# A change to a kernel

A Trainium2 kernel in raw Bass. Each change is traced through the code before it is run; then its result is given, and at the end why.

## The inputs

From the reference program:

~~~python
D_MODEL = 1024
BATCH = 1
SEQ = 512
DEPTH = 1
GRID_W = 64
N_Q_HEADS = 16
N_KV_HEADS = 4
HEAD_DIM = 64
ROPE_THETA = 10000.0
Q_BLOCK = 128
SSD_EXPAND = 2
D_INNER = SSD_EXPAND * D_MODEL
SSD_HEAD_DIM = 64
N_SSD_HEADS = D_INNER // SSD_HEAD_DIM
N_SSD_GROUPS = 4
D_STATE = 128
D_CONV = 5
CHUNK = 128
D_FF = 4 * D_MODEL
EPS = 1e-6
ATTN_Q_DIM = N_Q_HEADS * HEAD_DIM
ATTN_KV_DIM = N_KV_HEADS * HEAD_DIM
CONV_DIM = D_INNER + 2 * N_SSD_GROUPS * D_STATE
D_IN_PROJ = ATTN_Q_DIM + 2 * ATTN_KV_DIM + CONV_DIM + D_INNER + 2 * N_SSD_HEADS + 2 * D_MODEL
DEPTH_2 = 2
N_A = max(1, DEPTH_2 // 2)
N_B = DEPTH_2 - N_A
D_RNN = 1280
RNN_BLOCKS = 10
RNN_BW = D_RNN // RNN_BLOCKS
CONV_WIDTH = 4
LRU_C = 8.0
N_HEADS = 8
QK_NOPE = 128
QK_ROPE = 64
V_DIM = 128
KV_RANK = 256
Q_RANK = 384
ATTN_SCALE = (QK_NOPE + QK_ROPE) ** -0.5
_drawn_inputs = setup_inputs
def setup_inputs(seed=0):
    out = dict(first_inputs(seed))
    for name, value in second_inputs(seed + 1).items():
        if name != "x":
            out[name + "_2"] = value
    return out
def setup_inputs(seed=0):
    import zlib
    import numpy as np
    out = dict(_drawn_inputs(seed))
    spreads = {}
    factors = {'norm1_w': 8.0,
     'norm2_w': 5.822,
     'q_norm_w': 8.0,
     'k_norm_w': 8.0,
     'conv_b': 8.0,
     'ssd_D': 8.0,
     'ssd_norm_w': 8.0,
     'norm_a_2': 4.027,
     'b_rg_2': 8.0,
     'b_ig_2': 8.0,
     'norm_kv_2': 8.0,
     'kv_norm_2': 8.0,
     'norm_b_2': 8.0,
     'q_norm_2': 8.0,
     'final_norm_2': 2.839}
    for name, (base, spread) in spreads.items():
        noise = np.random.default_rng([zlib.crc32(name.encode()), seed]).standard_normal(out[name].shape)
        drawn = base * np.exp(spread * noise) if base else spread * noise
        out[name] = __import__('jax').numpy.asarray(drawn.astype(out[name].dtype))
    for name, factor in factors.items():
        out[name] = (out[name] * factor).astype(out[name].dtype)
    return out
~~~

## The kernel

This version passes the check below. Parts that the changes do not touch are left out, as marked.

~~~python
from contextlib import ExitStack
import concourse.bass as bass
from concourse import mybir
F32 = mybir.dt.float32
F32R = mybir.dt.float32r
BF16 = mybir.dt.bfloat16
ALU = mybir.AluOpType
ACT = mybir.ActivationFunctionType
AX = mybir.AxisListType.X
P = 128
D_MODEL, SEQ = 1024, 512
N_Q, N_KV, HD = 16, 4, 64
D_INNER, N_GROUPS, D_STATE, N_SSD = 2048, 4, 128, 32
D_FF = 4096
D_RNN, RNN_BLOCKS = 1280, 10
N_HEADS, QK_NOPE, QK_ROPE, V_DIM, KV_RANK, Q_RANK = 8, 128, 64, 128, 256, 384
# ... lines 17 to 20 left out
NCH = SEQ // P
PAIRS = D_INNER // P
# ... lines 23 to 27 left out
RT = D_RNN // P
# ... lines 29 to 53 left out
def between(i):
    g, pg = i // PPG, i % PPG
    names = []
    if i + 1 < PAIRS:
        names.append(("xs", i + 1))
    else:
        names.append(("ga", EARLY_IN_SCAN[i][0]))
    if g + 1 < N_GROUPS and pg >= 2:
        names.append(("B" if pg == 2 else "C", g + 1))
    if g:
        names += [("so", g - 1, m) for m in range(pg * KT // PPG, (pg + 1) * KT // PPG)]
    if i + 1 < PAIRS:
        names.append(("z", i + 1))
    names += [("ga", m) for m in EARLY_IN_SCAN.get(i, ())[(i + 1 == PAIRS):]]
    return names
# ... lines 69 to 159 left out
TILES, ORDER, N_SLABS = plan()
# ... lines 161 to 175 left out
CONV_AT = {n: q for q, n in enumerate(CONV)}
NORMS = ([("n1", KT), ("ssd", PAIRS)] + [(name, 1) for name in QK] + [("n2", KT), ("na", KT), ("nkv", KT), ("ckv", CKT), ("cq", CQT), ("fin", KT)])
NORM_AT, STAT_AT, _n = {}, {}, 0
for _j, (_name, _w) in enumerate(NORMS):
# ... lines 180 to 182 left out
ROOT_AT = {name: j for j, name in enumerate(TOKEN_NORMS)}
POOLED = {"ssd": PAIRS - 1, "n2": KT - 2, "na": KT - 1, "nkv": KT - 1, "fin": KT - 2}
POOL_AT, SUM_AT, SQ_USED, _p, _s = {}, {}, [], 0, 0
for _name, _w in NORMS:
    POOL_AT[_name] = _p
    for _k in range(_w):
        if _k < POOLED.get(_name, 0):
            _p += _k > 0
            SQ_USED.append(("pool", max(_p, POOL_AT[_name] + 1)))
        else:
            _s += 1
            SQ_USED.append(("pe", _s))
# ... lines 195 to 199 left out
def slab_of(name):
    return TILES[name][1] // BPS
# ... lines 202 to 207 left out
class Steps:
    def __init__(self, eng, sem):
        self.eng, self.sem, self.n = eng, sem, 0
# ... lines 211 to 213 left out
    def settle(self):
        self.eng.wait_ge(self.sem, self.n)
def build(nc, d):
    with ExitStack() as ctx:
        stack = [ctx]
        def sb(name, shape, dt=F32):
            return stack[-1].enter_context(nc.sbuf_tensor(name, shape, dt))
        def sem(name):
            return ctx.enter_context(nc.semaphore(name))
        class Arena:
            def __enter__(self):
                stack.append(ExitStack())
# ... lines 226 to 237 left out
        tbc = sb("dt_bias_and_A_log", [P, 4 * N_SSD])
# ... lines 239 to 255 left out
        with Arena():
            ga_early = sb("gates_early", [P, N_EARLY, SEQ])
            with Arena():
                piece = [sb(f"ada_piece{b}", [P, ADA_W]) for b in range(ADA_RING)]
                acc = sb("ada_acc", [P, ADA_W])
            with Arena():
# ... lines 262 to 268 stand in the diff
                CB = [sb(n, [P, SEQ]) for n in ("CB_f", "CB_b")]
                prev = sb("states", [P, 2, 3, P])
                xsF = [sb(f"x_feat{b}", [P, SEQ]) for b in range(2)]
                R2 = 2 * N_SSD
# ... lines 273 to 278 stand in the diff
                rope1 = sb("rope1_table", [P, 2, SEQ])
                kHL = [sb(f"k_hi_over_lo{g}", [P, SEQ], F32R) for g in range(N_KV)]
                kH = [sb(f"k_hi{g}", [HD + 1, SEQ], F32R) for g in range(N_KV)]
                qHH = [sb(f"q_hi_twice{b}", [P, SEQ], F32R) for b in range(Q_RING)]
# ... lines 283 to 318 left out
        bank = [ctx.enter_context(nc.psum_tensor(f"bank{i}", [P, SEQ], F32)) for i in range(8)]
        PST = bank[2]
        XT, STF, STB, YP = bank[3:7]
        M, S, OP, DEN = bank[3:5], bank[5:7], bank[7], bank[4]
# ... lines 323 to 340 left out
        hiA, hiB, hiC, hiY, hiK, hiX = (sem(f"hi_{n}") for n in "ABCYKX")
        rdyA, rdyB, rdyC, rdyY, rdyK, rdyX = (sem(f"ready_{n}") for n in "ABCYKX")
        dt_turned = sem("dt_turned")
        sp_x, sp_e = sem("softplus_arg"), sem("softplus_exp")
# ... lines 345 to 350 stand in the diff
                                                                           "CB_psum", "CB_masked"))
        m_ready, ce_ready, st_done, rec_done = sem("M_ready"), sem("CE_ready"), sem("states_psum"), sem("states_run")
        y_done, y_ev, yz_ready = sem("y_psum"), sem("y_out"), sem("y_gated")
        k_ready, q_ready, fills = sem("k_ready"), sem("q_ready"), sem("fills")
# ... lines 355 to 389 left out
        def _(sp):
# ... lines 391 to 401 left out
            whole = (N_SLABS - RAW_RING + 1) // RAW_RING * RAW_RING
# ... lines 403 to 407 left out
            for s in range(whole, N_SLABS):
# ... lines 409 to 415 left out
        def _(pool):
            def fill_attention():
                parts = [(vv[:, :, :, HD:HD + 1], 1.0)]
                parts += [(r32(kH[g][HD:HD + 1, :]), 1.0) for g in range(N_KV)]
                for n, (part, value) in enumerate(parts):
                    nc.gpsimd.memset(part, value).then_inc(fills, 1)
                    pool.wait_ge(fills, n + 1)
            def add_square(norm, k):
# ... lines 424 to 433 left out
                nc.gpsimd.tensor_tensor(sq_sum[:, :], first[:, :], sq[n % 2][:, :], ALU.add).then_inc(sq_added, 1)
            squares = {}
            for i in range(1, PAIRS - 1):
                squares.setdefault(slab_of((between(i + 1) or [("so", N_GROUPS - 1, 0)])[0]) + 4, []).append(("ssd", i))
            for norm, kind in (("n2", "wo"), ("na", "m2"), ("nkv", "oa"), ("fin", "ob")):
                for m in range(1, POOLED[norm]):
                    tile = (kind, FQ - 1, m) if kind == "m2" else (kind, 1, m) if kind == "oa" else (kind, m)
                    squares.setdefault(min((TILES[tile][1] + TILES[tile][2] - 1) // BPS + RING, N_SLABS), []).append((norm, m))
            def add_probs(h):
# ... lines 443 to 445 left out
                nc.gpsimd.tensor_tensor(den_sum[:, P:SEQ], PT2[:, 0, P:SEQ], PT2[:, 1, P:SEQ], ALU.add).then_inc(den_added, 1)
                for c in range(2, NCH):
                    pool.wait_ge(exp2, NCH * h + c + 1)
                    pool.wait_ge(den_added, (NCH - 1) * h + c - 1)
                    nc.gpsimd.tensor_tensor(den_sum[:, c * P:SEQ], den_sum[:, c * P:SEQ], PT2[:, c, c * P:SEQ], ALU.add)\
                        .then_inc(den_added, 1)
            heads = {}
            for h in range(N_HEADS):
                last = ("gh", h + 2) if 0 < h < N_HEADS - 2 else ("qn", min(h + 1, N_HEADS - 1))
                at = (TILES[last][1] + TILES[last][2] - 1) // BPS + (1 if h + 2 < N_HEADS else RAW_RING)
                heads.setdefault(min(at, N_SLABS), []).append(h)
            def rotate(name):
                j = QK_AT[name]
                pool.wait_ge(s_rope, 16)
                pool.wait_ge(swapped, j + 1)
                if j:
# ... lines 462 to 467 stand in the diff
            def low(n, done):
                b = n % RING
                pool.wait_ge(hi_done, done)
# ... lines 471 to 480 stand in the diff
                    add_probs(h)
                if s == fill_at:
                    pool.wait_ge(lo_done, s)
                    pool.wait_ge(rdyB, PAIRS)
# ... lines 485 to 493 left out
            for norm, k in squares.get(N_SLABS, ()):
                add_square(norm, k)
        @block.scalar
        def _(act):
# ... lines 498 to 500 left out
            def hi_upto(s):
                while state["hi"] <= min(s, N_SLABS - 1):
                    n = state["hi"]
                    act.wait_ge(w_in[n % RAW_RING], 16 * (n // RAW_RING + 1))
                    if n >= RING:
                        act.wait_ge(gemm_done, LAST_TILE.get(n - RING, 0) + 1)
                    A(whi[n % RING][:, :], raw[n % RAW_RING][:, :], ACT.Copy).then_inc(hi_done, 1)
                    state["hi"] += 1
            def tile_in(name):
                hi_upto(slab_of(name) + AHEAD)
                wait_tile(act, name)
            def square(norm, k, src, scale=1.0):
# ... lines 513 to 516 left out
                A(sq[n % 2][:, :], src, ACT.Square, scale=scale).then_inc(sq_ready, 1)
            def root(norm, scale):
                act.wait_ge(stat_mm, SUM_AT[norm])
                A(by_token(norm), PST[:, 0:NCH], ACT.Sqrt, bias=eps, scale=scale).then_inc(std_ready, 1)
            def keep_rows(norm, out):
                act.wait_ge(rows_ready, ROOT_AT[norm] + 1)
                A(out[:, :], PST[:, :], ACT.Copy).then_inc(rows_kept, 1)
            act.wait_ge(s_in, 64)
            act.wait_ge(vec_prep, 1)
            A(cth, col("c", 0, KT), ACT.Tanh, scale=0.5).then_inc(c_th, 1)
# ... lines 527 to 531 left out
            for k in range(KT):
                act.wait_ge(nfull, k + 1)
                A(aH[:, k, :], t[k % 2][:, :], ACT.Identity, bias=modc[:, k:k + 1]).then_inc(hiA, 1)
# ... lines 535 to 541 left out
            def gate_early(name):
                tile_in(name)
                inc_evac(A(ga_early[:, name[1], :], gb(name)[:, :], ACT.Tanh, scale=0.5), name)
            def z_act(i):
# ... lines 546 to 548 left out
                A(zth[i % 2], gb(("z", i))[:, :], ACT.Tanh, scale=0.5).then_inc(z_th, 1)
            tile_in(("dt",))
            inc_evac(A(dtF, gb(("dt",))[0:R2, :], ACT.Copy), ("dt",))
            act.wait_ge(sp_x, 1)
            A(dtw[:, :, :], dtw[:, :, :], ACT.Exp).then_inc(sp_e, 1)
            A(tbc[:, R2:2 * R2], tbc[:, R2:2 * R2], ACT.Exp).then_inc(sp_e, 1)
            act.wait_ge(lam_e, 1)
# ... lines 556 to 561 stand in the diff
            act.wait_ge(cs_sb, 1)
            act.dma_start(d["cs"], csF).then_inc(cs_dram, 16)
            conv_act(("C", 0))
            act.wait_ge(tot_e, 1)
            A(wS[:, :, :], dtw[:, :, :], ACT.Exp).then_inc(wdec, 1)
            def load_cs(i):
                src = d["cs"].rearrange("(d h) n -> d h n", d=2)[:, 2 * i:2 * i + 2, :]
                act.dma_start(csB[:, :, :].rearrange("p (d h) n -> p d h n", d=2),
                              src.partition_broadcast(P)).then_inc(csb_in, 16)
# ... lines 571 to 574 left out
            for i in range(PAIRS):
                g = i // PPG
                if i % PPG == 0:
                    act.wait_ge(bt_done, g + 1)
                    A(BT[:, :, :], STB[:, :], ACT.Copy).then_inc(bt_ev, 1)
                act.wait_ge(csb_in, 16 * (i + 1))
                if i:
                    act.wait_ge(y_done, i)
# ... lines 583 to 596 stand in the diff
                    load_cs(i + 1)
                for name in between(i):
                    if name[0] == "z":
                        z_act(i + 1)
                    elif name[0] == "ga":
                        gate_early(name)
                    elif name[0] == "so":
                        hi_upto(slab_of(name) + AHEAD)
# ... lines 605 to 607 left out
                A(bH[:, i % KT, :], t_yz[i % 2], ACT.Copy, scale=w05[:, i:i + 1]).then_inc(hiB, 1)
                square("ssd", i, t_yz[i % 2], 0.5)
            hi_upto(slab_of(("so", N_GROUPS - 1, KT - 1)) + AHEAD)
            root("ssd", 1.0 / D_INNER)
            act.wait_ge(y_done, PAIRS)
            act.wait_ge(ce_ready, PAIRS)
            act.dma_start(rope1[:, :, :], d["rope1"]).then_inc(s_rope, 16)
            def qk_copy(name):
# ... lines 616 to 620 left out
                inc_evac(A(t[j % 2][:, :], gb(name)[:, :], ACT.Copy, scale=col(name[0] + "n")), name)
            def qk_root(name):
# ... lines 623 to 629 left out
                A(out[:, :], PST[:, :], ACT.Sqrt, bias=eps).then_inc(qk_std, 1)
            def max_row(h):
                act.wait_ge(rows_done, h + 1)
                A(qL[h % Q_RING][HD:HD + 1, :], ROW[0:1, :], ACT.Copy, scale=-1.0).then_inc(row_ready, 1)
            for n, name in enumerate(QK):
                hi_upto(slab_of(name) + AHEAD)
# ... lines 636 to 640 left out
                if name == ("q", QT - 3):
                    hi_upto(slab_of(("ga", EARLY_IN_QK[name])) + AHEAD)
# ... lines 643 to 646 left out
                if n == KVT:
                    for c in range(NCH):
# ... lines 649 to 651 left out
                        inc_evac(A(vv[:, c, :, 0:HD], gb(("v", c))[:, 0:N_KV * HD].rearrange("p (g d) -> p g d", g=N_KV),
                                   ACT.Copy), ("v", c))
            def round_pair(u):
                act.wait_ge(turned, u + 1)
                A(bH[:, u, :], OT[:, :], ACT.Copy).then_inc(hiB, 1)
            qk_root(QK[-1])
            for h in range(N_Q):
                for c in range(NCH):
# ... lines 660 to 663 left out
                    if (h, c) == (0, 2):
                        gate_early(("ga", EARLY_IN_QK[QK[-1]]))
                        hi_upto(slab_of(("gs", 0)) + AHEAD)
                    A(PT[:, c, :], S[n % 2][:, :], ACT.Exp, scale=HD ** -0.5).then_inc(exp_done, 1)
# ... lines 668 to 680 left out
            for m in range(KT):
                if m >= 2:
                    act.wait_ge(mrg, m - 1)
                if m >= N_EARLY:
                    tile_in(("ga", m))
                    inc_evac(A(t[m % 2][:, :], gb(("ga", m))[:, :], ACT.Tanh, scale=0.5), ("ga", m))
                tile_in(("gs", m))
                inc_evac(A(t[2 + m % 2][:, :], gb(("gs", m))[:, :], ACT.Tanh, scale=0.5), ("gs", m))
                hi_upto(slab_of(("wa", m)) + AHEAD)
                act.wait_ge(mrg, m + 1)
                A(cH[:, m, :], t[4 + m % 2][:, :], ACT.Copy, scale=0.5).then_inc(hiC, 1)
                hi_upto(slab_of(("gs" if m + 1 < N_EARLY else "ga", m + 1) if m + 1 < KT else ("wo", 0)) + AHEAD)
# ... lines 693 to 696 left out
            for m in range(KT):
                hi_upto(slab_of(("wo", m)) + AHEAD)
# ... lines 699 to 701 left out
            for k in range(KT):
                act.wait_ge(nfull, KT + k + 1)
                A(aH[:, k, :], t[k % 2][:, :], ACT.Identity, bias=modc[:, 3 * KT + k:3 * KT + k + 1]).then_inc(hiA, 1)
            for f in range(FQ):
# ... lines 706 to 713 left out
                for m in range(KT):
                    hi_upto(slab_of(("m2", f, m)) + AHEAD)
                    if f == FQ - 1:
                        wait_evac(act, ("m2", f, m))
                        A(aH[:, m, :], xF[:, m, :], ACT.Copy, scale=col("na", m)).then_inc(hiA, 1)
# ... lines 719 to 722 left out
            def conv_first(n):
# ... lines 724 to 727 left out
                A(xacc[n % XB][:, :], gb(("xb", n))[:, :], ACT.Identity, scale=col("cw2", 3 * RT + n),
                  bias=col("cb2", n)).then_inc(c20, 1)
            def conv_hi(n):
# ... lines 731 to 733 left out
                A(xH[n % XB][:, :], xacc[n % XB][:, :], ACT.Copy).then_inc(hiX, 1)
            def gates(n):
# ... lines 736 to 744 left out
                inc_evac(A(t[4 + n % 2][:, :], gb(("ig", n))[:, :], ACT.Tanh, scale=0.5,
                           bias=hbr[:, RT + n:RT + n + 1]), ("ig", n))
                wait_evac(act, ("rg", n))
                A(t2[:, n, :], t[2][:, :], ACT.Tanh, scale=nsp[:, n:n + 1], bias=nsp[:, n:n + 1]).then_inc(t2_done, 1)
                if n:
                    act.wait_ge(am1_done, n)
                A(t[3][:, :], t[2][:, :], ACT.Exp, scale=nsp2[:, n:n + 1], bias=nsp2[:, n:n + 1]).then_inc(a_exp, 1)
            def roots(first, count):
                for n in range(first, first + count):
# ... lines 754 to 756 left out
                    A(root_v[n % 2][:, :], t[n % 2][:, :], ACT.Sqrt, scale=-0.25).then_inc(s_done, 1)
                for n in range(first, first + count):
                    A(t2[:, n, :], t2[:, n, :], ACT.Identity, bias=ones[:, 0:1]).then_inc(a_full, 1)
            def gate_tanh(n):
# ... lines 761 to 764 left out
                A(sil[n % 2][:, :], gb(("gt", n))[:, :], ACT.Tanh, scale=0.5).then_inc(g_th, 1)
            def gate_hi(n):
                act.wait_ge(y2_ready, n + 1)
                dst, ev = (bH[:, n, :], hiB) if n < KT else (yH[n - KT][:, :], hiY)
                A(dst, yF[:, :], ACT.Copy, scale=0.5).then_inc(ev, 1)
# ... lines 770 to 786 left out
            for m in range(KT):
                hi_upto(slab_of(("oa", 1, m)) + AHEAD)
                wait_evac(act, ("oa", 1, m))
                A(aH[:, m, :], xF[:, m, :], ACT.Copy, scale=col("nkv", m)).then_inc(hiA, 1)
# ... lines 791 to 796 left out
            for k in range(KT):
# ... lines 798 to 801 left out
                A(bH[:, k, :], xF[:, k, :], ACT.Copy, scale=col("nb", k)).then_inc(hiB, 1)
# ... lines 803 to 814 left out
            for i in range(CKT):
                act.wait_ge(ck_x, i + 1)
                A(ckH[:, i, :], t[i % 2][:, :], ACT.Copy).then_inc(hiK, 1)
# ... lines 818 to 820 left out
            def gate_tanh2(h):
# ... lines 822 to 825 left out
                A(G[h % 3][:, :], gb(("gh", h))[:, :], ACT.Tanh, scale=0.5).then_inc(gh_th, 1)
# ... lines 827 to 831 left out
            def key_hi(h):
                tile_in(("kn", h))
                A(knH[h % 2][:, :], gb(("kn", h))[:, :], ACT.Copy).then_inc(kn_hi, 1)
            def query_hi(h):
                tile_in(("qn", h))
                A(qnH[h % 2][:, :], gb(("qn", h))[:, :], ACT.Copy).then_inc(qn_hi, 1)
            def max_row2(h):
                act.wait_ge(rows2, h + 1)
                A(qrL[h % 2][QK_ROPE:QK_ROPE + 1, :], M[0][0:1, :], ACT.Copy, scale=-1.0).then_inc(row2, 1)
            def round_head(h):
                act.wait_ge(yb, h + 1)
                A(aH[:, h, :], t[2][:, :], ACT.Copy, scale=0.5).then_inc(hiA, 1)
            for i in range(CQT):
                act.wait_ge(ck_x, CKT + i + 1)
                A(cqH[:, i, :], t[i % 2][:, :], ACT.Copy).then_inc(hiK, 1)
# ... lines 847 to 854 left out
            for h in range(N_HEADS):
                for c in range(NCH):
# ... lines 857 to 861 left out
                    A(PT2[:, c, c * P:SEQ], S[n % 2][:, c * P:SEQ], ACT.Exp,
                      scale=(QK_NOPE + QK_ROPE) ** -0.5).then_inc(exp2, 1)
# ... lines 864 to 876 left out
            for m in range(KT):
                hi_upto(slab_of(("ob", m)) + AHEAD)
# ... lines 879 to 882 left out
        def _(pe):
            mm = nc.tensor.matmul
# ... lines 885 to 896 left out
            def split_mm(out, lh, ll, rh, rl, first, last):
                mm(out, lh, rh, start=first, stop=False)
                mm(out, lh, rl, start=False, stop=False)
                return mm(out, ll, rh, start=False, stop=last)
            def feature_tile(name, hi, lo, ready=None, mid=None):
                start(name)
                blocks = TILES[name][2]
                for k, (b, o) in enumerate(weights(name)):
# ... lines 905 to 911 left out
            def tile_pair(names, hi, lo, ready):
# ... lines 913 to 915 left out
                for k, parts in enumerate(zip(*(weights(name) for name in names))):
# ... lines 917 to 930 left out
            def sum_squares(src, first, last):
                for c in range(NCH):
                    ins = mm(PST[:, c:c + 1], src[:, c * P:(c + 1) * P], ones[:, 0:1], start=(first and c == 0),
                             stop=(last and c == NCH - 1))
                return ins
            def stat(norm, k):
                n0, w = STAT_AT[norm]
                pooled = POOLED.get(norm, 0)
# ... lines 939 to 945 left out
            def qk_stat(name):
# ... lines 947 to 952 left out
                mm(PST[:, :], blk64, sq[n % 2][:, :], start=True, stop=True).then_inc(stat_mm, 1)
# ... lines 954 to 959 left out
            def ada_reduce(src, j):
# ... lines 961 to 963 left out
                for b in range(ADA_W // P):
                    ins = mm(ADA[:, b:b + 1], src[:, b * P:(b + 1) * P], ones[:, 0:1], start=True, stop=True)
# ... lines 966 to 973 left out
            for c in range(NCH):
                ins = nc.tensor.transpose(XT[:, c * R2:(c + 1) * R2], dtF[:, c * P:(c + 1) * P], ident[0:R2, 0:R2])
# ... lines 976 to 979 left out
            for c in range(NCH):
                for dd, tri in ((0, trif), (1, trib)):
                    r = slice(dd * N_SSD, (dd + 1) * N_SSD)
                    mm(STB[:, c * R2 + dd * N_SSD:c * R2 + (dd + 1) * N_SSD], tri, aT[:, c, r], start=True, stop=True)
                    mm(YP[r, c * P:(c + 1) * P], aT[:, c, r], tri, start=True, stop=True)
                ins = mm(STF[:, c * R2:(c + 1) * R2], ones, aT[:, c, :], start=True, stop=True)
# ... lines 986 to 994 left out
                half = name[1] % 2 * PPG
                feature_tile(name, lambda k: bH[:, half + k, :], lambda k: bL[:, half + k, :], (rdyB, PPG * name[1]), mid)
            for i in range(PAIRS):
                g, pg = i // PPG, i % PPG
# ... lines 999 to 1004 stand in the diff
                if pg == 0:
                    pe.wait_ge(conv_done, CONV_AT[("C", g)] + 1)
                    if g:
                        pe.wait_ge(bt_ev, g)
# ... lines 1009 to 1012 left out
                    for c in range(NCH):
                        w = slice(c * P, (c + 1) * P)
                        ins = mm(STF[:, w], BF[g % 2][:, w], CF[g % 2][:, w], start=True, stop=True)
                    ins.then_inc(cb_done, 1)
                names = between(i)
# ... lines 1018 to 1020 left out
                pe.wait_ge(xs_sc, i + 1)
# ... lines 1022 to 1024 left out
                    pe.wait_ge(rec_done, i)
                for c in range(NCH - 1):
                    mm(STF[:, c * P:(c + 1) * P], BT[:, c, :], XS[0][:, c, :], start=True, stop=True)
                    ins = mm(STB[:, c * P:(c + 1) * P], BT[:, c + 1, :], XS[1][:, c + 1, :], start=True, stop=True)
# ... lines 1029 to 1035 stand in the diff
                    pe.wait_ge(y_ev, i)
                halves = [slice(hh * HD, (hh + 1) * HD) for hh in range(2)]
                for c in range(NCH):
                    w = slice(c * P, (c + 1) * P)
                    for hh, hp in enumerate(halves):
# ... lines 1041 to 1052 stand in the diff
                mixer_tile(("so", N_GROUPS - 1, m), mid=(lambda: stat("ssd", PAIRS - 1)) if m == 0 else None)
            W2 = KVT * P
            def value_tiles():
                blk = list(weights(("v", 0)))
# ... lines 1057 to 1065 left out
            def scores_for_max(h, i):
# ... lines 1067 to 1072 left out
                mm(M[i % 2][:, :], qHH[h % Q_RING][:, i * P:(i + 1) * P], kHL[h // 4][:, :], start=True,
# ... lines 1074 to 1081 left out
            def scores(h, c):
# ... lines 1083 to 1087 left out
                w = slice(c * P, (c + 1) * P)
                if n >= 2:
                    pe.wait_ge(exp_done, n - 1)
                mm(S[n % 2][:, :], kHL[g][:, w], qHH[b][:, :], start=True, stop=False)
                mm(S[n % 2][:, :], kH[g][:, w], qL[b][:, :], start=False, stop=True).then_inc(qk_done, 1)
            def values(h, c):
# ... lines 1094 to 1097 left out
                for i in range(NCH):
                    ins = mm(OQ[h % 2][:, i * W:(i + 1) * W], PT[:, c, i * P:(i + 1) * P], vv[:, c, h // 4, :],
                             start=(c == 0 and i == 0), stop=(c == NCH - 1 and i == NCH - 1))
                ins.then_inc(pv_done, 1)
            def turn_pair(u):
                pe.wait_ge(o_ev, 2 * (u + 1))
                if u:
                    pe.wait_ge(rdyB, PAIRS + u)
# ... lines 1106 to 1114 left out
            for n, name in enumerate(QK):
# ... lines 1116 to 1120 left out
                if name in (("q", QT - 3), ("q", QT - 2)):
                    if name[1] == QT - 3:
                        pe.wait_ge(y_ev, PAIRS)
# ... lines 1124 to 1148 left out
            for m in range(KT):
# ... lines 1150 to 1152 left out
                feature_tile(("wa", m), in_b, in_b_lo, (rdyB, PAIRS))
# ... lines 1154 to 1230 left out
            def scores_for_max2(h, i):
# ... lines 1232 to 1248 left out
                mm(M[i % 2][:, w], identb, mask_qk, start=False, stop=True).then_inc(mxd2, 1)
# ... lines 1250 to 1254 left out
            def scores2(h):
                b = h % 2
                pe.wait_ge(row2, h + 1)
                for c in range(NCH):
# ... lines 1259 to 1266 left out
                    mm(S[n % 2][:, w], identb, mask_kq, start=False, stop=True).then_inc(qk2, 1)
            def values2(h, c):
# ... lines 1269 to 1272 left out
                mm(OP[:, q], vm[:, c, h % VHEADS, :], PT2[:, c, q], start=(c == 0), stop=(c == NCH - 1)).then_inc(pv2, 1)
            def denominator(h):
# ... lines 1275 to 1278 left out
                mm(DEN[:, P:SEQ], ones, den_sum[:, P:SEQ], start=True, stop=True).then_inc(den_done, 1)
# ... lines 1280 to 1318 left out
        def _(ve):
# ... lines 1320 to 1324 left out
            v(V.tensor_scalar(w05, col("ssdn", 0, PAIRS), 0.5, None, ALU.mult))
# ... lines 1326 to 1329 left out
            v(V.tensor_scalar(csl, cth, 0.5, 0.5, ALU.mult, ALU.add))
            v.settle()
            v(V.tensor_tensor(csl, csl, col("c", 0, KT), ALU.mult))
            v.settle()
            def ada_add(p, into):
# ... lines 1335 to 1343 left out
                else:
                    ve.wait_ge(ada_acc, p)
                    V.scalar_tensor_tensor(into[:, :], src[:, :], csl[:, k:k + 1], into[:, :], ALU.mult,
                                           ALU.add).then_inc(ada_acc, 1)
            def ada_finish(j):
                ve.wait_ge(ada_red, j + 1)
                w = slice(2 * KT * j, 2 * KT * (j + 1))
                V.tensor_tensor(modc[:, w], ADA[:, 0:2 * KT], col("bada", 2 * KT * j, 2 * KT), ALU.add)\
# ... lines 1352 to 1358 left out
            def norm_split(n0, gain, hi, lo, hi_sem, hi0, rdy, shift=None):
                def low(k):
# ... lines 1361 to 1363 left out
                    else:
                        ins = V.scalar_tensor_tensor(lo[:, k, :], t[k % 2][:, :], shift(k), r32(hi[:, k, :]), ALU.add,
# ... lines 1366 to 1385 left out
            v(V.scalar_tensor_tensor(gain1, modc[:, KT:2 * KT], 1.0, col("norm1", 0, KT), ALU.add, ALU.mult))
            v.settle()
            wait_rows("n1")
            norm_split(0, lambda k: gain1[:, k:k + 1], aH, aL, hiA, 0, rdyA, lambda k: modc[:, k:k + 1])
            def log1p(e, z, z2, p):
                v(V.tensor_scalar(p, e, 2.0, None, ALU.add))
                v.settle()
                v(V.reciprocal(p, p))
                v.settle()
                v(V.scalar_tensor_tensor(z, e, 2.0, p, ALU.mult, ALU.mult))
                v.settle()
                v(V.scalar_tensor_tensor(z2, z, 0.25, z, ALU.mult, ALU.mult))
                v.settle()
                v(V.tensor_scalar(p, z2, 1.0 / (2 * LOG_TERMS + 1), None, ALU.mult))
                v.settle()
                for k in range(LOG_TERMS - 1, 0, -1):
                    v(V.scalar_tensor_tensor(p, p, 1.0 / (2 * k + 1), z2, ALU.add, ALU.mult))
                    v.settle()
                v(V.scalar_tensor_tensor(p, p, 1.0, z, ALU.add, ALU.mult))
                v.settle()
            def conv_taps(name):
# ... lines 1407 to 1410 left out
                v(V.tensor_scalar(out[:, :], src[:, :], cwh[:, 2 * 24 + i:2 * 24 + i + 1],
                                  cwh[:, 5 * 24 + i:5 * 24 + i + 1], ALU.mult, ALU.add))
                v.settle()
                for n, j in enumerate((0, 1, 3, 4)):
                    sh = j - 2
                    o = slice(max(0, -sh), SEQ - max(0, sh))
                    s = slice(max(0, sh), SEQ + min(0, sh))
                    ins = V.scalar_tensor_tensor(out[:, o], src[:, s], cwh[:, j * 24 + i:j * 24 + i + 1], out[:, o],
                                                 ALU.mult, ALU.add)
                    if n < 3:
                        v(ins)
                        v.settle()
                    else:
                        inc_evac(ins, name)
            def conv_silu(name):
# ... lines 1426 to 1429 left out
                V.scalar_tensor_tensor(dst[:, :], t[2 + q % 2][:, :], 1.0, out[:, :], ALU.add, ALU.mult)\
                    .then_inc(conv_done, 1)
            def z_gate(i):
                name = ("z", i)
                ve.wait_ge(z_th, i + 1)
                inc_evac(V.scalar_tensor_tensor(zth[i % 2], zth[i % 2], 1.0, gb(name)[:, :], ALU.add, ALU.mult), name)
            ve.wait_ge(dt_turned, 1)
            psum = XT[:, 0:NCH * R2].rearrange("p (c r) -> p c r", c=NCH)
            bias = tbc[:, None, 0:R2].broadcast_to([P, NCH, R2])
            v(V.tensor_tensor(dtT[:, :, :], psum, bias, ALU.add))
            v.settle()
            V.scalar_tensor_tensor(dtw[:, :, :], dtT[:, :, :], -1.0, dtT[:, :, :], ALU.mult, ALU.min).then_inc(sp_x, 1)
            ve.wait_ge(sp_e, 1)
# ... lines 1443 to 1448 stand in the diff
            for name in (("B", 0), ("C", 0)):
                conv_taps(name)
                conv_silu(name)
# ... lines 1452 to 1457 stand in the diff
            conv_taps(("xs", 0))
            ve.wait_ge(wdec, 1)
            v(V.tensor_tensor(wS[:, :, :], wS[:, :, :], dtT[:, :, :], ALU.mult))
            v.settle()
            conv_silu(("xs", 0))
            z_gate(0)
            def so_evac(name):
# ... lines 1465 to 1468 left out
                else:
                    inc_evac(V.tensor_tensor(xF[:, m, :], xF[:, m, :], gb(name)[:, :], ALU.add), name)
# ... lines 1471 to 1474 left out
                                       ALU.subtract).then_inc(rdyB, 1)
            for i in range(PAIRS):
                g, pg = i // PPG, i % PPG
                ve.wait_ge(xt_done, i + 1)
# ... lines 1479 to 1485 stand in the diff
                ins.then_inc(xs_sc, 1)
                if i:
                    gated_low(i - 1)
                if pg == 0:
                    ve.wait_ge(cb_done, g + 1)
                    for buf, tri in zip(CB, (trif, trib)):
                        V.tensor_tensor(buf[:, :].rearrange("p (c l) -> p c l", c=NCH),
# ... lines 1493 to 1495 left out
                V.tensor_tensor(Ex[:, :, :], Ex[:, :, :], CF[g % 2][:, None, :].broadcast_to([P, 4, SEQ]), ALU.mult)\
                    .then_inc(ce_ready, 1)
                names = between(i)
                if i + 1 < PAIRS:
                    conv_taps(names.pop(0))
                ve.wait_ge(st_done, i + 1)
                v(V.tensor_copy(prev[:, 0, 0, :], STF[:, 0:P]))
                v(V.tensor_copy(prev[:, 1, 2, :], STB[:, 2 * P:3 * P]))
                for n in (1, 2):
                    v.settle()
                    for dd, slot, src in ((0, n, n - 1), (1, 2 - n, 3 - n)):
                        ps = (STF, STB)[dd]
                        c = n if dd == 0 else 3 - n
                        for hh in range(2):
                            hp = slice(hh * HD, (hh + 1) * HD)
                            h = dd * N_SSD + 2 * i + hh
                            st = ps[:, (c if dd == 0 else c - 1) * P + hh * HD:(c if dd == 0 else c - 1) * P + (hh + 1) * HD]
                            ins = V.scalar_tensor_tensor(prev[:, dd, slot, hp], prev[:, dd, src, hp],
                                                         decB[:, c, h:h + 1], st, ALU.mult, ALU.add)
                            if n == 2 and dd == 1 and hh == 1:
# ... lines 1516 to 1519 left out
                    if name[0] in ("B", "C"):
                        conv_taps(name)
                ve.wait_ge(cb_ev, 2 * (g + 1))
                for dd in range(2):
# ... lines 1524 to 1529 stand in the diff
                for name in between(i):
                    if name[0] in ("xs", "B", "C"):
                        conv_silu(name)
                if i + 1 < PAIRS:
                    z_gate(i + 1)
                ve.wait_ge(y_done, i + 1)
                wait_evac(ve, ("z", i))
                yz = t_yz[i % 2]
                V.scalar_tensor_tensor(yz, yz, col("ssdD", i), YP[:, :], ALU.mult, ALU.add).then_inc(y_ev, 1)
                ve.wait_ge(y_ev, i + 1)
                V.tensor_tensor(yz, yz, zth[i % 2], ALU.mult).then_inc(yz_ready, 1)
            gated_low(PAIRS - 1)
# ... lines 1542 to 1547 left out
            def rotated(name):
                ve.wait_ge(rot_step, 2 * (QK_AT[name] + 1))
                v(V.tensor_tensor(t[3][:, :], t[3][:, :], t[2][:, :], ALU.add))
                v.settle()
# ... lines 1552 to 1555 left out
            def half_inverse(name, half):
                ve.wait_ge(qk_std, QK_AT[name] + 1)
                src, w = std_last if name == QK[-1] else std, slice(half * SEQ // 2, (half + 1) * SEQ // 2)
                v(V.reciprocal(rstd[:, w], src[:, w]))
            def turn_k(j):
# ... lines 1561 to 1563 left out
                for hh in range(2):
                    g, hp = 2 * j + hh, slice(hh * HD, (hh + 1) * HD)
                    ins = V.tensor_tensor(t[2][0:HD, :], t[3][hp, :], rstd[hp, :], ALU.mult)
                    if hh:
                        ins.then_inc(rope_done, 1)
                        ve.wait_ge(rope_done, QK_AT[("k", j)] + 1)
                    else:
                        v(ins)
                        v.settle()
                    v(V.tensor_copy(kHL[g][0:HD, :], t[2][0:HD, :]))
                    v(V.tensor_copy(kH[g][0:HD, :], t[2][0:HD, :]))
                    v.settle()
# ... lines 1576 to 1581 left out
            def split_q(h):
                b, u = h % Q_RING, h // 2
                own, other = (slice(0, HD), slice(HD, P)) if h % 2 == 0 else (slice(HD, P), slice(0, HD))
# ... lines 1585 to 1588 left out
                v.settle()
                V.tensor_tensor(qL[b][0:HD, :], qF[own, u, :], r32(qHH[b][own, :]), ALU.subtract).then_inc(q_ready, 1)
            def share(h):
# ... lines 1592 to 1599 left out
                v.settle()
                V.tensor_tensor(out, o[:, :, 0:HD], inv[:, :, None].broadcast_to([P, NCH, HD]), ALU.mult).then_inc(o_ev, 1)
            def split_pair(u):
                ve.wait_ge(hiB, PAIRS + u + 1)
# ... lines 1604 to 1646 left out
            ve.wait_ge(rdyB, PAIRS + QT)
            for m in range(KT):
# ... lines 1649 to 1663 left out
                V.tensor_tensor(out[:, :], out[:, :], xF[:, m, :], ALU.add).then_inc(mrg, 1)
# ... lines 1665 to 1751 left out
            def decay(n):
                ve.wait_ge(t2_done, n + 1)
                ve.wait_ge(a_exp, n + 1)
                V.scalar_tensor_tensor(t2[:, n, :], t[3][:, :], 1.0, t2[:, n, :], ALU.add, ALU.mult).then_inc(am1_done, 1)
# ... lines 1756 to 2050 left out
~~~

## The check

Each version is built for the chip and then run in the instruction-level simulator with its race detector on. The run must end, and the outputs must be finite and agree with the reference within bounds. A version can fail by a data race, a semaphore race, a deadlock, NaN or inf, wrong values, a read of memory that it has not written, or a refusal by the build. The simulator fills memory that was never written with NaN and refuses most reads of bytes that still belong to an earlier tile.

## Change 1, to the kernel above

~~~diff
--- before.py
+++ after.py
@@ -262,7 +262,7 @@
                 csB = sb("cs_rows", [P, 4, SEQ])
                 Ex = sb("C_decayed", [P, 4, SEQ])
                 Dm = sb("M", [P, 4, SEQ])
-                XS = [sb(n, [P, NCH, P]) for n in ("X_state_f", "X_state_b", "X_f", "X_b")]
+                XS = [sb(n, [P, NCH, P]) for n in ("X_state_f", "X_state_b", "X_tok")]
                 BF = [sb(f"B_feat{b}", [P, SEQ]) for b in range(2)]
                 CF = [sb(f"C_feat{b}", [P, SEQ]) for b in range(2)]
                 BT = sb("B_tok", [P, NCH, P])
@@ -273,6 +273,7 @@
                 dtT, csT, aT, wS, decB, dtw = (sb(n, [P, NCH, R2]) for n in ("dt", "cs", "a", "dt_decay", "chunk_decay",
                                                                               "dt_work"))
                 dtx = sb("dt_work2", [P, NCH, R2])
+                lnT, lnCs = dtx, sb("log_dt_minus_cs", [P, NCH, R2])
                 dtF = Dm[0:R2, 1, :]
                 csF = Dm[0:R2, 0, :]
             with Arena():
@@ -345,6 +346,8 @@
         a_ready, cs_done, cs_ev, tot_e, cs_sb, cs_dram = (sem(n) for n in ("dt_a", "cs_psum", "cs_tok", "decay_arg",
                                                                            "cs_rows_sb", "cs_rows_dram"))
         wdec, decb = sem("decay_state"), sem("decay_chunk")
+        dt_floor, ln_ready, lncs_ready, back_exp, x_kept = (sem(n) for n in (
+            "dt_floor", "log_dt", "log_dt_minus_cs", "backward_exponents", "x_by_token"))
         csb_in, e_ready, ed_ready = sem("cs_in"), sem("C_decay"), sem("M_exp")
         conv_th, conv_done, z_th = sem("conv_tanh"), sem("conv_done"), sem("z_tanh")
         xt_done, xs_sc, bt_done, bt_ev, cb_done, cb_ev = (sem(n) for n in ("x_turned", "x_scaled", "B_turned", "B_tok",
@@ -462,6 +465,21 @@
                     pool.wait_ge(rope_done, j)
                 nc.gpsimd.tensor_tensor(t[3][:, :], t[j % 2][:, :], rope1[:, 0, :], ALU.mult).then_inc(rot_step, 1)
                 nc.gpsimd.tensor_tensor(t[2][:, :], t[2][:, :], rope1[:, 1, :], ALU.mult).then_inc(rot_step, 1)
+            def backward_exponents(i):
+                pool.wait_ge(csb_in, 16 * (i + 1))
+                if i:
+                    pool.wait_ge(y_done, i)
+                else:
+                    pool.wait_ge(lncs_ready, 1)
+                for r in (2, 3):
+                    h = N_SSD + 2 * i + r % 2
+                    for c in range(NCH):
+                        w = slice(c * P, (c + 1) * P)
+                        nc.gpsimd.tensor_scalar(Dm[:, r, w], csB[:, r, w], lnCs[:, c, h:h + 1], lnT[:, c, h:h + 1],
+                                                ALU.add, ALU.min).then_inc(back_exp, 1)
+            backward = {}
+            for i in range(PAIRS):
+                backward.setdefault(slab_of((between(i))[0]) + 4, []).append(i)
             turns = {}
             for name in QK:
                 turns.setdefault(slab_of(name) + RING + (QK_AT[name] <= KVT), []).append(name)
@@ -471,10 +489,12 @@
                 nc.gpsimd.tensor_tensor(wlo[b][:, :], raw[n % RAW_RING][:, :], r32(whi[b][:, :]), ALU.subtract)\
                     .then_inc(lo_done, 1)
             fill_at = slab_of(("so", N_GROUPS - 1, KT - 1))
-            stops = sorted({0, fill_at, *turns, *squares, *heads, N_SLABS} - {n for n in (*turns, *squares) if n > N_SLABS})
+            stops = sorted({0, fill_at, *turns, *squares, *heads, *backward, N_SLABS} - {n for n in (*turns, *squares) if n > N_SLABS})
             for s, end in zip(stops, stops[1:]):
                 for name in turns.get(s, ()):
                     rotate(name)
+                for i in backward.get(s, ()):
+                    backward_exponents(i)
                 for norm, k in squares.get(s, ()):
                     add_square(norm, k)
                 for h in heads.get(s, ()):
@@ -556,6 +576,8 @@
             A(lt[:, RT:2 * RT], lt[:, 0:RT], ACT.Exp).then_inc(lam_l, 1)
             conv_act(("B", 0))
             hi_upto(slab_of(("C", 0)) + AHEAD)
+            act.wait_ge(dt_floor, 1)
+            A(lnT[:, :, :], lnT[:, :, :], ACT.Ln).then_inc(ln_ready, 1)
             act.wait_ge(cs_done, 1)
             A(csF, YP[0:R2, :], ACT.Copy).then_inc(cs_sb, 1)
             A(decB[:, :, :], STF[:, 0:NCH * R2], ACT.Exp).then_inc(decb, 1)
@@ -583,14 +605,19 @@
                 A(Ex[:, :, :], csB[:, :, :], ACT.Exp).then_inc(e_ready, 1)
                 if between(i):
                     hi_upto(slab_of(between(i)[0]) + AHEAD)
-                for r in range(4):
-                    h = (r // 2) * N_SSD + 2 * i + r % 2
-                    for c in range(NCH):
-                        w = slice(c * P, (c + 1) * P)
-                        a(A(Dm[:, r, w], csB[:, r, w], ACT.Abs, bias=csT[:, c, h:h + 1]))
-                    if r % 2:
-                        a.settle()
-                        A(Dm[:, r - 1:r + 1, :], Dm[:, r - 1:r + 1, :], ACT.Exp, scale=-1.0).then_inc(ed_ready, 1)
+                chunks = [(r, 2 * i + r, c, slice(c * P, (c + 1) * P)) for r in range(2) for c in range(NCH)]
+                for r, h, c, w in chunks:
+                    a(A(Dm[:, r, w], csB[:, r, w], ACT.Abs, bias=csT[:, c, h:h + 1]))
+                a.settle()
+                if i == 0:
+                    act.wait_ge(ln_ready, 1)
+                for r, h, c, w in chunks:
+                    ins = A(Dm[:, r, w], Dm[:, r, w], ACT.Exp, bias=lnT[:, c, h:h + 1], scale=-1.0)
+                ins.then_inc(ed_ready, 1)
+                act.wait_ge(xs_sc, i + 1)
+                A(XS[2][:, :, :], XT[:, :], ACT.Copy).then_inc(x_kept, 1)
+                act.wait_ge(back_exp, 2 * NCH * (i + 1))
+                A(Dm[:, 2:4, :], Dm[:, 2:4, :], ACT.Exp).then_inc(ed_ready, 1)
                 if i + 1 < PAIRS:
                     act.wait_ge(e_ready, i + 1)
                     act.wait_ge(ed_ready, 2 * (i + 1))
@@ -999,6 +1026,7 @@
                 pe.wait_ge(conv_done, CONV_AT[("xs", i)] + 1)
                 if i:
                     pe.wait_ge(xs_sc, i)
+                    pe.wait_ge(x_kept, i)
                 for c in range(NCH):
                     ins = nc.tensor.transpose(XT[:, c * P:(c + 1) * P], xsF[i % 2][:, c * P:(c + 1) * P], ident)
                 ins.then_inc(xt_done, 1)
@@ -1029,7 +1057,8 @@
                 ins.then_inc(st_done, 1)
                 for name in names:
                     mixer_tile(name)
-                pe.wait_ge(m_ready, 2 * (i + 1))
+                pe.wait_ge(m_ready, 3 * (i + 1))
+                pe.wait_ge(x_kept, i + 1)
                 pe.wait_ge(ce_ready, i + 1)
                 pe.wait_ge(rec_done, i + 1)
                 if i:
@@ -1041,12 +1070,10 @@
                         mm(YP[hp, w], XS[2][:, c, hp], Dm[:, hh, w], start=True, stop=False)
                     if c:
                         for hh, hp in enumerate(halves):
-                            mm(YP[hp, w], prev[:, 0, c - 1, hp], Ex[:, hh, w], start=False, stop=False)
+                            ins = mm(YP[hp, w], prev[:, 0, c - 1, hp], Ex[:, hh, w], start=False, stop=(c == NCH - 1))
                     if c < NCH - 1:
                         for hh, hp in enumerate(halves):
-                            mm(YP[hp, w], prev[:, 1, c, hp], Ex[:, 2 + hh, w], start=False, stop=False)
-                    for hh, hp in enumerate(halves):
-                        ins = mm(YP[hp, w], XS[3][:, c, hp], Dm[:, 2 + hh, w], start=False, stop=True)
+                            ins = mm(YP[hp, w], prev[:, 1, c, hp], Ex[:, 2 + hh, w], start=False, stop=True)
                 ins.then_inc(y_done, 1)
             pe.wait_ge(nfull, KT)
             for m in range(KT):
@@ -1443,6 +1470,7 @@
             log1p(dtw[:, :, :], decB[:, :, :], dtx[:, :, :], wS[:, :, :])
             v(V.scalar_tensor_tensor(dtT[:, :, :], dtT[:, :, :], 0.0, wS[:, :, :], ALU.max, ALU.add))
             v.settle()
+            V.tensor_scalar(lnT[:, :, :], dtT[:, :, :], 1e-37, None, ALU.max).then_inc(dt_floor, 1)
             ve.wait_ge(sp_e, 2)
             V.scalar_tensor_tensor(aT[:, :, :], dtT[:, :, :], -1.0, tbc[:, None, R2:2 * R2].broadcast_to([P, NCH, R2]),
                                    ALU.mult, ALU.mult).then_inc(a_ready, 1)
@@ -1452,6 +1480,8 @@
             ve.wait_ge(cs_done, 1)
             v(V.tensor_scalar(csT[:, :, :], STB[:, 0:NCH * R2], -1.0, None, ALU.mult))
             v.settle()
+            ve.wait_ge(ln_ready, 1)
+            V.tensor_tensor(lnCs[:, :, :], csT[:, :, :], lnT[:, :, :], ALU.add).then_inc(lncs_ready, 1)
             ve.wait_ge(decb, 1)
             V.tensor_tensor(dtw[:, :, :], STF[:, 0:NCH * R2].rearrange("p (c r) -> p c r", c=NCH), csT[:, :, :],
                             ALU.add).then_inc(tot_e, 1)
@@ -1479,7 +1509,7 @@
                 if i:
                     ve.wait_ge(y_done, i)
                 xt = XT[:, :].rearrange("p (c h d) -> p c h d", c=NCH, h=2)
-                for n, (buf, tab, dd) in enumerate(((XS[0], wS, 0), (XS[1], wS, 1), (XS[2], dtT, 0), (XS[3], dtT, 1))):
+                for n, (buf, tab, dd) in enumerate(((XS[0], wS, 0), (XS[1], wS, 1))):
                     h0 = dd * N_SSD + 2 * i
                     ins = V.tensor_tensor(buf[:, :, :].rearrange("p c (h d) -> p c h d", h=2), xt,
                                           tab[:, :, h0:h0 + 2, None].broadcast_to([P, NCH, 2, HD]), ALU.mult)
@@ -1524,6 +1554,8 @@
                     ve.wait_ge(ed_ready, 2 * i + dd + 1)
                     V.tensor_tensor(Dm[:, 2 * dd:2 * dd + 2, :], Dm[:, 2 * dd:2 * dd + 2, :],
                                     CB[dd][:, None, :].broadcast_to([P, 2, SEQ]), ALU.mult).then_inc(m_ready, 1)
+                ve.wait_ge(m_ready, 3 * i + 2)
+                V.tensor_tensor(Dm[:, 0:2, :], Dm[:, 0:2, :], Dm[:, 2:4, :], ALU.add).then_inc(m_ready, 1)
                 for name in names:
                     if name[0] == "so":
                         so_evac(name)
~~~

### Trace

1. The hunks, in order.
- `XS` shrinks to three buffers; `XS[2]` becomes unscaled token-major x.
- `lnT` aliases `dtx`; `lnCs` is a new [128, 4, 64] fp32 tile.
- New semaphores: `dt_floor`, `ln_ready`, `lncs_ready`, `back_exp`, `x_kept`.
- Pool `backward_exponents(i)` writes `Dm[:, 2:4]` from `csB`, `lnCs`, `lnT`.
- The pool stops gain `slab_of(between(i)[0]) + 4`.
- ACT takes `Ln` of `lnT` in place.
- ACT loop: `Abs`/`Exp` on rows 0 and 1 only, a copy of `XT` (bank 3) to `XS[2]`, `Exp` on rows 2 and 3.
- PE waits `x_kept >= i` before the transposes into `XT`.
- PE waits `m_ready >= 3(i+1)` and `x_kept >= i+1`.
- PE drops the `XS[3]` matmuls and moves `stop`.
- DVE writes the floored dt into `lnT`.
- DVE writes `lnCs = csT + lnT`.
- DVE scales only `XS[0]` and `XS[1]`.
- DVE adds `Dm[:, 2:4]` into `Dm[:, 0:2]`, a third `m_ready`.

2. Space. One [128, 4, 128] fp32 buffer (2048 B) goes and `lnCs` (1024 B) comes, so the arena shrinks by 1 KiB per partition.

3. Arithmetic. The forward rows give exp(-|csB - cs| + ln dt) = dt·exp(-|Δ|). In `mm(YP, XS[2][:, c, hp], Dm[:, hh, w])` the partition is the contracted token, so dt lands on the same token as the old scaling of x. The backward rows give min(csB - cs + ln dt, ln dt) = ln dt + min(Δ, 0). With a ≤ 0 and a cumulative sum that includes more terms at the output token, Δ ≤ 0 inside the mask, so this equals -|Δ| there. Outside the mask the exponent is capped at ln dt, so the value is finite and `trib` in `CB[1]` zeroes it. The 1e-37 floor is a normal fp32, so ln dt ≥ -85.2 and no -inf arises. Heads are `2i+r` forward and `N_SSD+2i+r%2` backward, as in the old `h`.

4. The `lnT` chain. `log1p` uses `dtx` as `z2` and ends in `v.settle()`, so the floor write follows the last read. ACT waits `dt_floor >= 1` before `Ln`. DVE waits `ln_ready` before `lnCs`, after a settle on `csT`. ACT waits `ln_ready` at i = 0 before using `lnT` as bias. Pool waits `lncs_ready` at i = 0, which lies behind `ln_ready`. Does the early `dt_floor` wait block ACT? DVE needs only `sp_e >= 1` to reach it, and ACT gave that earlier. Both new names are written before they are read.

5. `Dm` rows 2 and 3. Pool for pair i waits `y_done >= i`. That follows PE's `m_ready >= 3i`, so DVE's add of pair i-1 has finished reading these rows. ACT waits `back_exp >= 8(i+1)`: 8, 16, …, 128, with eight increments per pair. DVE waits `ed_ready >= 2i+2` before multiplying. `dtF` and `csF` alias rows 1 and 0, which pool never writes.

6. The DVE add. `m_ready` stands at 3i on entry, the multiplies raise it to 3i+2, and the wait `3*i+2` covers both. PE waits 3, 6, …, 48, matching three increments per pair.

7. `csB` overwrite. `load_cs(i+1)` follows `ed_ready >= 2(i+1)`. The second increment sits on the `Exp` that waited `back_exp`, so pool's reads of `csB` are complete. The `Abs` reads were settled by `a.settle()`.

8. Bank 3. Could ACT's copy of `XT` overlap another engine's access? The Trainium skill, PSUM — Partial Sum Buffer, says two engines on one bank and quadrant collide, reads included.
- DVE reads: `act.wait_ge(xs_sc, i + 1)` sits on the last DVE read, so ACT starts after them.
- PE writes of pair i: ordered through `xt_done`, then `xs_sc`.
- PE writes of pair i+1: held by `x_kept >= i+1`.
- DVE reads of pair i+1: behind `xt_done`.
- The last pair: `M[0]` is also bank 3, and PE passes `x_kept >= 16` first.
- `gb` banks are defined in left-out lines; banks 2 to 6 are named otherwise in the scan.

9. `XS[2]`. ACT rewrites it for pair i after `y_done >= i`, so PE's earlier reads are done, and PE reads after `x_kept >= i+1`. The copy takes [128, 512] into [128, 4, 128], the same form as the `BT` copy, with equal element counts.

10. `YP` accumulation. For c = 0: start, then the backward matmul with stop. For c = 1, 2: start, forward, backward with stop. For c = 3: start, forward with stop. Each chunk and half has one start and one stop, the halves sit in different quadrants, and `ins` is the last matmul.

11. Deadlock: where does pool block? At stop s = slab(between(i)[0]) + 4, pool has produced low slabs below s and then waits `csb_in >= 16(i+1)` and `y_done >= i`.
- For i = 1, `y_done >= 1` needs PE to finish `between(0)` = xs1, z1, ga0. These precede xs2 = `between(1)[0]`, so their slabs lie below the stop.
- For a middle pair, `y_done >= i` needs only `between(i-1)` tiles, again earlier than `between(i)[0]`.
- Reaching s needs `hi_done` up to slab+3. ACT calls `hi_upto(slab + AHEAD)` before its `back_exp` wait. `AHEAD`, `RING` and `BPS` are left out, so this cannot be closed by number. The squares of pair i-1 use the identical stop expression, `between(i+1)[0] + 4` for square i. They had to be reached too, although ACT did not block on them within the same pair.
- If slab+3 needed PE to free a ring slot with a tile later than `between(i)`, a cycle would form. PE runs `between(i)` before it waits `m_ready`, needing `xs_sc`, which does not depend on pool's `backward_exponents(i)`. ACT's `hi_upto` in the `so` branch comes after the `back_exp` wait, so the first call must cover slab+3.

12. Order within a stop. Backward(i) runs before square(i-1). Square(i-1) is issued by ACT at the end of its pair i-1 or later, and backward(i) needs only `csb_in` and `y_done`, both independent of that add. Placing it first avoids a cycle through `back_exp`. PE's `between(i)` tiles may span beyond s (a group with `so` tiles), but pool resumes once `y_done >= i`, which is already met.

13. Pair 0. Pool blocks on `csb_in >= 16` and `lncs_ready` at slab(xs1)+4. Those need tiles dt, B0 and C0, all earlier than xs1, so their low slabs exist.

14. Legality. Pool's `tensor_scalar` has all operands in SBUF and two fp32 pointer scalars. Its neighbours touch `wlo`, `raw` and `sq_sum`, not `Dm`, and its eight writes are disjoint slices.

15. Weighing. No printed line shows a race, a count mismatch or a wrong value. The riskiest new access is ACT's read of bank 3, closed by `act.wait_ge(xs_sc, i + 1)` and `pe.wait_ge(x_kept, i)`. The residual risk is a deadlock if `AHEAD` is below 3, which the printed lines do not decide. The version is expected to pass.

Verdict before the run: it passes the check (chance of passing: 70 in 100).

### Result

The version passed the check. It also gave the right result on a Trainium2 chip.

## Why change 1 passed

A near version failed with a data race:

~~~text
PsumBankConflict: PSUM bank conflict (core 0): Activation READ(bank3) and the earlier DVE READ(bank3) both use PSUM bank 3, partitions 0-31, and nothing orders them: the earlier instruction is DVE instruction #77 and engine Activation is only synchronized with DVE instructions through #74.
Prior Instruction I-14320 : DVE TensorTensor out=[dt.float32@X_state_b_set:[[512, 128], [1, 512]]] in=[dt.float32@bank3_set:[[512, 128], [1, 512]], dt.float32@dt_decay_set+32:[[256, 128], [64, 4], [1, 2], [0, 64]]] op=AluOpType.mult  update:S[x_scaled]++1
[cut]
~~~

From that version to this one:

~~~diff
--- before.py
+++ after.py
@@ -615,5 +615,5 @@
                     ins = A(Dm[:, r, w], Dm[:, r, w], ACT.Exp, bias=lnT[:, c, h:h + 1], scale=-1.0)
                 ins.then_inc(ed_ready, 1)
-                act.wait_ge(xt_done, i + 1)
+                act.wait_ge(xs_sc, i + 1)
                 A(XS[2][:, :, :], XT[:, :], ACT.Copy).then_inc(x_kept, 1)
                 act.wait_ge(back_exp, 2 * NCH * (i + 1))
~~~

The most fragile place is the new ScalarE copy `A(XS[2][:, :, :], XT[:, :], ACT.Copy)`. `XT` is `bank[3]`, which VectorE also reads in the same pair to form `XS[0]` and `XS[1]`. The Trainium skill, PSUM — Partial Sum Buffer, states the deciding rule: two engines on one bank and quadrant at once collide, read against read included, and the readers can get wrong data.

The near version waited `xt_done >= i + 1`. That orders the copy after TensorE's transposes only, and VectorE waits on the same count, so both readers are released together. The message names that pair: Activation READ(bank3) against the DVE `TensorTensor` I-14320, which writes `X_state_b`, reads `bank3` and updates `x_scaled`. It is DVE instruction #77, while ScalarE was synchronized only through #74.

In this version `act.wait_ge(xs_sc, i + 1)` waits on the increment that this very instruction carries, the last VectorE read of `XT` in the pair. It also implies `xt_done`, since VectorE waits for that first. On the other side, `pe.wait_ge(x_kept, i)` holds the next transposes until the copy has finished. In the original kernel ScalarE's printed pair loop had no read of `XT`, so `pe.wait_ge(xs_sc, i)` sufficed.

The trace in hindsight. One claim is not borne out by the printed lines: step 12 says that placing `backward_exponents(i)` before the square avoids a cycle through `back_exp`, but ScalarE issues `square("ssd", i - 1, ...)` at the end of pair i-1, before its `back_exp` wait of pair i, so no such cycle is shown for the other order. Step 8 decided it: it asked about read against read on bank 3 and closed it with `act.wait_ge(xs_sc, i + 1)`, the line the near version lacks. Step 11 rested on left-out values of `AHEAD`, `RING` and `BPS`; the run ended, which settles that deadlock doubt. Step 8's remark on the `gb` banks, step 13's tile order and step 3's sign of Δ inside the backward mask also rested on left-out lines; the passing check and the right result on the chip support them.

To carry over. When a change adds a second engine as reader of a PSUM bank, check that the two reads are ordered against each other, as here by a wait for the other reader's completion increment, and not only each behind the producer's, because two reads from different engines on one bank and quadrant collide.
